# A change to a kernel

A Trainium2 kernel in raw Bass. Each change is traced through the code before it is run; then its result is given, and at the end why.

## The inputs

From the reference program:

~~~python
D_MODEL = 1024
BATCH = 1
SEQ = 256
DEPTH = 2
GRID_W = 64
CTX_LEN = 256
N_BRANCH = 3
BRANCH_W = 1024
Q_BLOCK = 128
EPS = 1e-6
ROPE_BASE = 10000.0
NEG_INF = -1e30
MLA_HEADS = 8
MLA_NOPE = 64
MLA_ROPE = 32
MLA_V = 128
MLA_Q_RANK = 384
MLA_KV_RANK = 256
DIFF_HEADS = 8
DIFF_HD = 64
DIFF_V = 2 * DIFF_HD
SWA_HEADS = 16
SWA_KV_HEADS = 4
SWA_GROUP = SWA_HEADS // SWA_KV_HEADS
SWA_HD = 64
WINDOW = 128
IN_SPLITS = (MLA_Q_RANK, MLA_KV_RANK, MLA_ROPE,
             DIFF_HEADS * 2 * DIFF_HD, DIFF_HEADS * 2 * DIFF_HD, DIFF_HEADS * DIFF_V,
             SWA_HEADS * SWA_HD, SWA_KV_HEADS * SWA_HD, SWA_KV_HEADS * SWA_HD,
             N_BRANCH * BRANCH_W, N_BRANCH * D_MODEL)
D_IN = sum(IN_SPLITS)
DEPTH_2 = 4
N_MIXERS = 3
CHUNK = 128
A_WIDTH = 2 * D_MODEL
A_GROUPS = 8
A_GROUP_DIM = A_WIDTH // A_GROUPS
HEAD_DIM = 128
B_HEADS = D_MODEL // HEAD_DIM
B_PATTERNS = ((128, 1), (512, 4), (2048, 16))
N_B_GROUPS = len(B_PATTERNS)
B_WIDTH = B_HEADS * HEAD_DIM
def setup_inputs(seed=0):
    out = dict(first_inputs(seed))
    for name, value in second_inputs(seed + 1).items():
        if name != "x":
            out[name + "_2"] = value
    return out
def setup_inputs(seed=0):
    import zlib
    import numpy as np
    out = dict(_drawn_inputs(seed))
    spreads = {}
    factors = {'b_mod': 3.304,
     'norm_g': 3.666,
     'mla_q_norm': 8.0,
     'mla_kv_norm': 8.0,
     'diff_subln': 6.383,
     'swa_sink': 8.0,
     'b_q_gain_2': 5.345,
     'b_k_gain_2': 6.35}
    for name, (base, spread) in spreads.items():
        noise = np.random.default_rng([zlib.crc32(name.encode()), seed]).standard_normal(out[name].shape)
        drawn = base * np.exp(spread * noise) if base else spread * noise
        out[name] = __import__('jax').numpy.asarray(drawn.astype(out[name].dtype))
    for name, factor in factors.items():
        out[name] = (out[name] * factor).astype(out[name].dtype)
    return out
~~~

## The kernel

This version passes the check below. Parts that the changes do not touch are left out, as marked.

~~~python
import math
from contextlib import ExitStack
import concourse.bass as bass
import numpy as np
from concourse import mybir
F32 = mybir.dt.float32
F32R = mybir.dt.float32r
ALU = mybir.AluOpType
ACT = mybir.ActivationFunctionType
AX_X = mybir.AxisListType.X
P = 128
D = 1024
KD = D // P
CTX_TILES = (0, 1)
# ... lines 15 to 29 left out
PART_SLOTS = 4
# ... lines 31 to 44 left out
SUMMED = ((0, 4), (0, 5), (1, 0), (1, 1), (1, 2), (1, 3), (1, 4), (1, 5))
# ... lines 46 to 54 left out
def summed_sides(l, j):
    return (1,) if l and j > 3 else (0, 1)
# ... lines 57 to 60 left out
    def sem(self, name):
        if name not in self.sems:
            self.sems[name] = self.ctx.enter_context(self.nc.semaphore(name))
        return self.sems[name]
    def up(self, name, key=None):
        self.count[name] = self.count.get(name, 0) + 1
        self.seen[name, key] = (name, self.count[name])
        return self.sem(name), 1
# ... lines 69 to 72 left out
    def at(self, name, key=None):
        if not self.known:
            return self.sem(name), 1
        other, value = self.known[name, key]
        if other == "emptied":
            return self.emptied(value)
        return self.sem(other), value
# ... lines 80 to 85 left out
    def filled(self, key):
        b, n = self.bank(key)
        return self.sem(f"bank{b}_filled"), n
    def emptied(self, key):
        b, n = self.bank(key)
        return self.sem(f"bank{b}_emptied"), n
    def empties(self, key):
        return self.sem(f"bank{self.bank(key)[0]}_emptied"), 1
class Unit:
    def __init__(self, kind, key, tiles, left, src, rows, col, width, **more):
        self.kind, self.key, self.tiles, self.left, self.width = kind, key, tiles, left, width
# ... lines 97 to 100 left out
        self.at = []
        self.riders = []
        self.pfirst = self.plast = None
def plan():
    steps, chunks, to_split = [], [], []
# ... lines 106 to 110 left out
    def place(u):
        u.pfirst = len(to_split)
        for n, chunk in enumerate(u.chunks):
            u.at.append(len(chunks))
            if u.kind != "mod":
                to_split.append(len(chunks))
            chunks.append(chunk)
            if u.key in CARRIERS and n % 2:
                sums, m = riding.pop(0)
                sums.at.append(len(chunks))
                u.riders.append((n, sums, m))
                chunks.append(sums.chunks[m])
        u.plast = len(to_split) - 1
# ... lines 124 to 129 stand in the diff
        steps[n] = ("gemm", steps[n][1], before)
    steps.append(("condition",))
    steps.append(("norm", 0, ALL_TILES))
    for l in (0, 1):
# ... lines 134 to 171 left out
        def finish(r):
            if r:
                gemm("z", ("z", l, r, 0), qt, ("h", l), w_in, D, OFF_Z + D * r, 512, j=0, l=l, r=r, tail=(l, r, qt))
# ... lines 175 to 182 stand in the diff
                     across=l == 0)
            if r == 2:
                steps.append(("gates", l, (0, 1) if l == 0 else (1,)))
# ... lines 186 to 192 left out
        for name, col, tiles in (("dq", OFF_DQ, qt), ("dk", OFF_DK, ALL_TILES)):
            for j in range(2):
                gemm("rope", (name, l, j), tiles, ("h", l), w_in, D, col + 512 * j, 512, j=j, name=name,
                     pool="wide" if j else "turn4")
# ... lines 197 to 225 left out
            gemm("update", ("o", l, j), qt, ("acc", l), ("w_out", l), D, 512 * j, 512, j=j, l=l, by_tile=renewing)
# ... lines 227 to 229 left out
        kind, j = i % 3, i // 3
# ... lines 231 to 278 left out
                gemm("add", ("x2", i, q), LAT_TILES, ("by",), ("b_w_out_2", j), D, 512 * q, 512, j=q, by_tile=q == 0)
# ... lines 280 to 306 left out
    return CTX_TILES if t in CTX_TILES else ALL_TILES
# ... lines 308 to 311 left out
def program(nc, dram, out, known):
    ctx = ExitStack()
    with ctx:
        S = Signals(nc, ctx, known)
        steps, chunks, to_split = plan()
        units = [s[1] for s in steps if s[0] == "gemm"]
        top = [(nc.sbuf_base + 63) // 64 * 64]
        def place(name, shape, dt=F32, at=None):
            size = 4 * int(np.prod(shape[1:]))
            where = top[0] if at is None else at
            if at is None:
                top[0] += (size + 31) // 32 * 32
            return nc.alloc_sbuf_tensor_at(name, shape, dt, offset=where)
# ... lines 325 to 343 left out
        KH = place("k_high", [P, 8, 512], F32R, at=R + K16)
# ... lines 345 to 352 left out
        KL_K = place("k_low_by_k", [P, 4, 512], F32R, at=R + K16 + K16 // 2)
# ... lines 354 to 365 left out
        XN = place("x_normed", [P, 4, D], at=R + 3 * K16)
# ... lines 367 to 376 left out
        JUNK = place("squares_junk", [P, 2, D], at=R)
        U = place("a_u", [P, 2, 2048], at=R)
        VV = place("a_v", [P, 2, 2048], at=R + K16)
        WIDEH = place("wide_high", [P, 16, 256], F32R, at=R + 2 * K16)
# ... lines 381 to 391 left out
        XC = place("c_x", [P, 2, 2048], at=R)
# ... lines 393 to 399 stand in the diff
        SMASK = place("tril", [P, 1, P])
        VCOL = place("vec_cols", [P, NVEC])
        VCOL2 = place("vec2_cols", [P, NVEC2])
        CCOL = place("cond_cols", [P, 2 * KD])
        COND = place("cond", [P, KD, 2])
        SIGC = place("cond_sigmoid", [P, KD, 2])
# ... lines 406 to 411 stand in the diff
# ... lines 412 to 421 left out
        STAT = place("stats", [P, 3, 32])
# ... lines 423 to 426 left out
        banks = [ctx.enter_context(nc.psum_tensor(f"bank{b}", [P, 512], F32)) for b in range(8)]
        POOL = {"wide": (0, 1, 2, 3), "turn": (4, 5), "out": (6, 7), "turn4": (4, 5, 6, 7), "out_turned": (6,), "back": (7,)}
        def mod_sums(l, j):
            if SUMMED.index((l, j)) % 2 == 0:
                return PTS[:, 0:1024].rearrange("p (s n) -> p s n", s=2)
            return SUMS_X if (l, j) in ((0, 5), (1, 3)) else SUMS_V
        def stage(n):
            return STG[:, 512 * (n % 4):512 * (n % 4) + 512]
# ... lines 435 to 441 left out
        def ps(key):
            return banks[S.bank(key)[0]]
# ... lines 444 to 561 left out
        def rotating(key):
            st = stage(turning_no[key])
            return st[:, 0:256], st[:, 256:512]
        def parted(u, b, lat):
# ... lines 566 to 573 stand in the diff
            if l:
                return [(rows, QH[:, h, cols], QL_LAT[:, h, :])]
            return [(rows, QH[:, h, cols], (QL_ACC if name == "dq" else QL_X)[:, h, cols])]
# ... lines 577 to 587 left out
        def _(sp):
            def rows(name, src, at, count, which):
# ... lines 590 to 607 left out
            sp.dma_start(IDENT[:, :], dram["k_ident"]).then_inc(S.sem("ident_landed"), 16)
# ... lines 609 to 617 left out
                    sp.dma_start(out[0, P * (t - 2):P * (t - 2) + P, cols], X[:, t, cols]).then_inc(S.sem("stored"), 16)
# ... lines 619 to 625 stand in the diff
                load(ROWS[at:at + count, which, :], src, "rows_landed")
            def mix_maps(l, qt):
# ... lines 628 to 633 left out
                for n, (t, h) in enumerate(todo):
                    nk = P * len(key_tiles(t))
                    p0, p1 = stage(n)[:, 0:nk], spare(n)[:, 0:nk]
                    if n + 1 < len(todo):
                        weight(n + 1, *todo[n + 1])
# ... lines 639 to 644 stand in the diff
                def spread(dst, src):
                    pool.dma_start(dst, src).then_inc(S.sem(f"rot_landed{l}"), 16)
                spread(KH[rows, 1:8, :], KH[rows, 0:1, :].to_broadcast([ROT, 7, 512]))
# ... lines 648 to 703 left out
            for t in ALL_TILES:
# ... lines 705 to 716 stand in the diff
            for t in ALL_TILES:
                x = dram["ctx"] if t in CTX_TILES else dram["x"]
# ... lines 719 to 726 stand in the diff
            load(BMASK[:, :, :], dram["k_b_mask"].rearrange("g p f -> p g f"), "b_mask_landed")
# ... lines 728 to 735 left out
            pool.wait_ge(*S.filled(("turn", "acc", 1, KD - 1)))
# ... lines 737 to 748 left out
            pool.wait_ge(S.sem("tables_landed"), 16 * 4)
        @block.tensor
        def _(pe):
# ... lines 752 to 757 left out
            def take(pool, key):
                b = POOL[pool][turns[pool] % len(POOL[pool])]
                turns[pool] += 1
                if uses[b]:
                    pe.wait_ge(*S.nth(f"bank{b}_emptied", uses[b]))
                uses[b] += 1
                S.use_bank(key, b, uses[b])
                return b
            def fills(b):
                return S.up(f"bank{b}_filled")
            def once(event):
                sem, value = event
                if (str(sem), value) not in waited:
                    waited.add((str(sem), value))
                    pe.wait_ge(sem, value)
# ... lines 773 to 833 left out
            def gemm(u, turned):
# ... lines 835 to 861 left out
                for n, (src, k0, kt, col, width) in enumerate(u.chunks):
# ... lines 863 to 881 left out
                    for t in u.tiles:
# ... lines 883 to 902 left out
                        if n == len(u.chunks) - 1:
                            mm.then_inc(*fills(b))
                            if t == u.tiles[-1]:
                                S.same("w_used", c, f"bank{b}_filled")
                        elif t == u.tiles[-1]:
# ... lines 908 to 913 stand in the diff
                last = u.width // P - 1
# ... lines 915 to 989 left out
            def turn(key, parts, pool="turn", after=()):
                for event in after:
                    once(S.at(*event))
                b = take(pool, key)
                for src, col in parts:
                    p, m = src.shape
                    mm = pe.transpose(banks[b][0:m, col:col + p], src, IDENT[0:p, 0:p])
                mm.then_inc(*fills(b))
# ... lines 998 to 1011 left out
            def modulation(l, j):
                if l or j > 3:
                    sum_up(l, j)
                elif j > 1:
                    select(l, j, "wide")
                    if j == 3:
                        for k in (6, 7):
# ... lines 1019 to 1031 stand in the diff
                b = take(pool, ("turn", "mod", l, j))
                for f in range(4):
                    mm = pe.matmul(banks[b][:, 2 * f:2 * f + 2], MODROW[0:98, P * (f % 2):P * (f % 2) + P],
                                   SEL[0:98, f // 2, :], start=True, stop=True)
                mm.then_inc(*fills(b))
# ... lines 1037 to 1041 left out
            def renewed(p):
                s, k, _, _ = side_piece(p)
# ... lines 1044 to 1065 left out
                          [(("turn", "c", l, k), [(MC[:, t, P * k:P * k + P], P * t) for t in tiles], "turn4",
                            [("c_normed", (l, part))]) for k in C_PIECES[part]])
                if part == "kv":
                    rot = slice(QR + KVR - NOPE, QR + KVR + ROT)
                    turn_late(3, [(("turn", "rot", l), [(MC[:, t, rot], P * t) for t in tiles], "turn4",
                                   [("k_rot", l)])])
            def turn_qk(u):
                width, pieces = qk_parts(u)
                for t in u.tiles:
                    once(S.at("staged", (u.key, t)))
                    st = stage(stage_no[u.key, t])
                    turn(("turn", u.key, t), [(st[:, width * n:width * n + width], P * n) for n in range(pieces)],
                         "turn4")
            def qk_ready(l, r, t, h):
                if r == 0:
                    once(S.at("q_parted", (l, items(l, 0, LAT_TILES if l else ALL_TILES).index((t, h - h % 2)))))
                    once(S.at("k_parted", (l, h // 2)))
                    once((S.sem(f"rot_landed{l}"), 16 * (6 if l else 2)))
                    return
                q, k = {1: ((("dq", l, h // 4), h % 4), (("dk", l, h // 4), h % 4)),
# ... lines 1086 to 1091 stand in the diff
                        once(S.emptied((("ukv", l, h // 2), "ctx" if kt in CTX_TILES else "lat")))
                        continue
                    once(S.emptied(({1: ("dv", l, h // 4), 2: ("sv", l)}[r], kt)))
# ... lines 1095 to 1200 left out
                                             for k in range(4 * half, 4 * half + 4)])
# ... lines 1202 to 1217 stand in the diff
# ... lines 1218 to 1221 left out
            def a_mix(i, j):
# ... lines 1223 to 1226 left out
                for t in LAT_TILES:
                    for g in range(0, 8, 2):
# ... lines 1229 to 1232 left out
                        mm.then_inc(*fills(b))
# ... lines 1234 to 1309 left out
            def c_pool(q):
# ... lines 1311 to 1313 left out
                for h in range(2):
# ... lines 1315 to 1321 left out
                    mm.then_inc(*fills(b))
            def store():
                pass
# ... lines 1325 to 1335 stand in the diff
                todo[step[0]](*step[1:])
        @block.scalar
        def _(act):
# ... lines 1339 to 1348 left out
            def link(ins):
                ins.then_inc(*S.up("scalar_step"))
                act.wait_ge(*S.nth("scalar_step", S.count["scalar_step"]))
            def prepare(upto):
                while prepared[0] < min(upto, len(to_split)):
                    n = prepared[0]
                    c = to_split[n]
                    _, _, kt, _, width = chunks[c]
                    raw, landed = landing(c)
                    act.wait_ge(*landed)
                    act.wait_ge(*S.at("w_used", to_split[n - PART_SLOTS] if n >= PART_SLOTS else last_in_part[n]))
                    nc.scalar.activation(WH[:, n % PART_SLOTS, 0:kt, 0:width], raw[:, 0:kt, 0:width],
                                         ACT.Copy).then_inc(*S.up("w_high", c))
                    prepared[0] += 1
# ... lines 1363 to 1368 left out
            def gemm(u, turned):
# ... lines 1370 to 1380 left out
                if u.key == ("o", 0, 1):
                    renew(u)
# ... lines 1383 to 1389 stand in the diff
                    if turned:
# ... lines 1391 to 1398 left out
            def rotate(u):
                blocks = u.width // P
                scale = q_scale(u) or 1.0
                for b in range(blocks + 1):
                    if b < blocks:
                        key = (u.key, b)
                        n = turning_no[key]
                        swapped, _ = rotating(key)
                        act.wait_ge(*S.filled(key))
                        if u.tiles[0] in CTX_TILES:
                            for rows, hi, _ in parted(u, b, False):
                                nc.scalar.activation(hi, ps(key)[rows, 0:256], ACT.Copy, scale=scale)
                        if n >= 4:
# ... lines 1412 to 1426 stand in the diff
                    act.wait_ge(*S.filled(("turn",) + mods[-1]))
                mods.append(key)
                nc.scalar.copy(MODROW[0:98, :], ps((key, 0))[0:98, 0:256]).then_inc(*S.empties((key, 0)))
# ... lines 1430 to 1679 left out
                    high(("turn", "rot", l), KH[NOPE:MQ, 0, :], ps(("turn", "rot", l))[NOPE:MQ, :])
            def turn_qk(u):
                for n in range(len(u.tiles)):
                    turn_piece(u, n)
            def turn_piece(u, n):
                width, pieces = qk_parts(u)
                for t in u.tiles[n:n + 1]:
# ... lines 1687 to 1691 left out
                    cols = slice(P * t, P * t + P)
                    j = u.more["j"]
                    nc.scalar.mul(QT[0:MQ, 4 * j:4 * j + 4, cols], src, SCALE[0]).then_inc(*S.empties(key))
            def attend_first(l, r, qt):
                load_table(ACT.Exp)
                attend(l, r, qt, 0, FIRST)
            def attend(l, r, qt, start=FIRST, stop=None):
                todo = items(l, r, qt)
                ring = 4 if r == 1 else 6
# ... lines 1701 to 1794 left out
            def gates(l, kinds):
                for s in kinds:
                    for j in range(2):
                        key = ("gate", l, s, j)
                        act.wait_ge(*S.filled(key))
                        nc.scalar.copy(gate(l, s, j), halves(ps(key)[:, :])).then_inc(*S.empties(key))
            def final_norm():
                act.wait_ge(*S.at("variance", "final"))
# ... lines 1803 to 1810 stand in the diff
                    act.wait_ge(*S.filled(key))
                    nc.scalar.copy(WST[:, 4 * h:4 * h + 4, :],
# ... lines 1813 to 1818 left out
            def turn_wide(i, q):
                for h in range(2):
                    k = 4 * q + 2 * h
                    key = ("turn", "wide", i, k // 2)
                    if i == 2:
                        act.wait_ge(*S.filled(key))
                        for n in range(2):
                            col = VEC2["c_scale"] + k + n
                            last = nc.scalar.activation(WIDEH[:, k + n, :], ps(key)[:, 256 * n:256 * n + 256],
                                                        ACT.Identity, scale=VCOL2[:, col:col + 1])
                        last.then_inc(*S.up("turned_high", key))
# ... lines 1830 to 1866 left out
            def store():
                pass
            by_key = {u.key: u for u in units}
# ... lines 1870 to 1880 stand in the diff
                todo[step[0]](*step[1:])
        @block.vector
        def _(dve):
# ... lines 1884 to 1886 left out
            by_key = {u.key: u for u in units}
            modulated = set()
            carried = {sums.at[m] - 1: (sums.at[m], sums, m) for u in units for _, sums, m in u.riders}
            def link(ins):
                ins.then_inc(*S.up("vector_step"))
                dve.wait_ge(*S.nth("vector_step", S.count["vector_step"]))
            def prepare(upto):
                while prepared[0] < min(upto, len(to_split)):
                    c = to_split[prepared[0]]
                    _, _, kt, _, width = chunks[c]
                    dve.wait_ge(*S.at("w_high", c))
                    s = prepared[0] % PART_SLOTS
                    raw, _ = landing(c)
                    if prepared[0] < PART_SLOTS:
                        dve.wait_ge(*S.at("w_used", last_in_part[PART_SLOTS + prepared[0]]))
                    v.tensor_tensor(WL[:, s, 0:kt, 0:width], raw[:, 0:kt, 0:width],
                                    WH[:, s, 0:kt, 0:width].bitcast(F32), ALU.subtract).then_inc(*S.up("w_low", c))
                    prepared[0] += 1
                    if c in carried:
                        add_modulation(*carried[c])
            def add_modulation(c, sums, m):
# ... lines 1908 to 1910 left out
                if m == 0:
                    dve.wait_ge(*S.at("cond"))
                    for r in (0, 1):
# ... lines 1914 to 1920 stand in the diff
                    for s in sides:
                        part, scale = mod_sums(l, j)[:, s, :], COND[:, k, s:s + 1]
                        if k == 0:
                            ins = v.tensor_scalar(part, raw[:, kk, :], scale, None, ALU.mult)
                        else:
                            dve.wait_ge(*S.at("mod_step", (l, j, s, k - 1)))
                            ins = v.scalar_tensor_tensor(out=part, in0=raw[:, kk, :], scalar=scale, in1=part,
# ... lines 1928 to 1932 left out
            def low(key, dst, src, hi, scale=None):
                dve.wait_ge(*S.at("turned_high", key))
                if scale is None:
                    ins = v.tensor_tensor(dst, src, hi.bitcast(F32), ALU.subtract)
                else:
                    ins = v.scalar_tensor_tensor(out=dst, in0=src, scalar=scale, in1=hi.bitcast(F32),
                                                 op0=ALU.mult, op1=ALU.subtract)
                ins.then_inc(*S.empties(key))
            def gemm(u, turned):
# ... lines 1942 to 1947 left out
                if u.key == ("o", 0, 1):
                    renew(u)
# ... lines 1950 to 1956 stand in the diff
# ... lines 1957 to 1961 left out
# ... lines 1962 to 1994 stand in the diff
                    kind = u.kind
                    j = u.more.get("j")
                    cols = slice(512 * j, 512 * j + 512) if j is not None else None
                    if kind == "mla_kv":
                        if t == "keys":
                            l = u.more["l"]
                            dve.wait_ge(*S.at("turned_high", key))
                            for m in range(2):
                                h = 2 * j + m
                                lo = mla_k_low(l, h, slice(0, NOPE), 512)
                                hi, k_all = KH[0:NOPE, h, :], src[NOPE * m:NOPE * m + NOPE, :]
                                if l and h > 3:
                                    hi, k_all = halves(hi), halves(k_all)
                                ins = v.tensor_tensor(lo, k_all, hi.bitcast(F32), ALU.subtract)
# ... lines 2009 to 2134 left out
                v.tensor_tensor(gain, gain, VCOL[:, VEC["final_norm"]:VEC["final_norm"] + KD],
                                ALU.mult).then_inc(*S.up("final_gain"))
            def condition():
# ... lines 2138 to 2141 left out
                for half in range(2):
                    ins = v.tensor_tensor(SEL[:, half, :], IDENT[:, 32 * half:32 * half + 2],
# ... lines 2144 to 2148 left out
            def lambda_sums():
                dve.wait_ge(S.sem("small_landed"), 16 * 10)
                dve.wait_ge(S.sem("tables_landed"), 16 * 4)
                link(v.tensor_tensor(LAMP[:, :, :, :], LAMV[:, :, 0::2, :], LAMV[:, :, 1::2, :], ALU.mult))
                v.tensor_reduce(LAMS[:, :, :], LAMP[:, :, :, :], AX_X, ALU.add).then_inc(*S.up("lam_sums"))
# ... lines 2154 to 2163 left out
            def modulation(l, j):
# ... lines 2165 to 2178 stand in the diff
                        a = VEC["norm_g"] + 4 * half
                        g = VCOL[:, a:a + 4].unsqueeze(2).to_broadcast([P, 4, 2])
                        v.scalar_tensor_tensor(out=HA[:, 0, 4 * half:4 * half + 4, :],
                                               in0=MODV[:, 0, KD + 4 * half:KD + 4 * half + 4, :], scalar=1.0, in1=g,
                                               op0=ALU.add, op1=ALU.mult).then_inc(*S.up("h_affine", (0, half)))
                if l and all((l, q) in modulated for q in range(4)) and ("h", l) not in modulated:
                    modulated.add(("h", l))
                    g = VCOL[:, VEC["norm_g"] + KD * l:VEC["norm_g"] + KD * l + KD].unsqueeze(2).to_broadcast([P, KD, 2])
                    v.scalar_tensor_tensor(out=HA[:, l, :, :], in0=MODV[:, l, KD:2 * KD, :], scalar=1.0, in1=g,
                                           op0=ALU.add, op1=ALU.mult).then_inc(*S.up("h_affine", l))
            def deviation(l, tiles):
# ... lines 2190 to 2193 left out
                v.tensor_scalar(STAT[:, 1, a:b], STAT[:, 0, a:b], 1.0 / D, EPS, ALU.mult,
                                ALU.add).then_inc(*S.up("variance", l))
# ... lines 2196 to 2456 left out
            def turn_y(l, r, qt):
                a = P * qt[0]
                for k in range(KD):
# ... lines 2460 to 2463 left out
                    low(key, YL[:, k, a:512], ps(key)[:, a:512], YH[:, k, a:512],
                        scale=VCOL[:, col:col + 1] if r == 1 else None)
            def turn_acc(l, qt, half):
# ... lines 2467 to 2469 left out
                for k in range(4 * half, 4 * half + 4):
                    key = ("turn", "acc", l, k)
                    if l == 0:
                        dve.wait_ge(*S.at("turned_high", key))
                        v.tensor_tensor(AL[:, k, :], ACC_T[:, k, :], AH_G[:, k, :].bitcast(F32),
                                        ALU.subtract).then_inc(*S.up("acc_split", k))
                        continue
# ... lines 2477 to 2490 stand in the diff
                dve.wait_ge(S.sem("b_mask_landed"), 16 * 8)
                for q in range(KD // 2):
# ... lines 2493 to 2501 left out
            def mask_spatial(i):
# ... lines 2503 to 2605 left out
            def store():
                pass
# ... lines 2608 to 2618 stand in the diff
                todo[step[0]](*step[1:])
# ... lines 2620 to 2667 left out
    _, known = built(None)
    nc, _ = built(known)
    r = _run(nc, [arrays], core_ids=[0])
    return r.results[0]["out_0_dram"]
~~~

## The check

Each version is built for the chip and then run in the instruction-level simulator with its race detector on. The run must end, and the outputs must be finite and agree with the reference within bounds. A version can fail by a data race, a semaphore race, a deadlock, NaN or inf, wrong values, a read of memory that it has not written, or a refusal by the build. The simulator fills memory that was never written with NaN and refuses most reads of bytes that still belong to an earlier tile.

## Change 1, to the kernel above

~~~diff
--- before.py
+++ after.py
@@ -124,6 +124,8 @@
         steps.append(("gemm", u, None))
         if u.riders and u.riders[-1][2] == len(u.riders[-1][1].chunks) - 1:
             steps.append(("modulation",) + u.riders[-1][1].key[1:])
+        if u.kind == "rope":
+            steps.append(("rotate", u))
         return u
     def with_turn(before):
         n = max(n for n, step in enumerate(steps) if step[0] == "gemm")
@@ -175,8 +177,6 @@
             gemm("z", ("z", l, r, 1), qt, ("h", l), w_in, D, OFF_Z + D * r + 512, 512, j=1, l=l, r=r,
                  tail=None if r else (l, r, qt))
             for j in range(2):
-                if r == 2 and j == 1:
-                    steps.append(("gate_diagonals", l, (0, 1) if l == 0 else (1,)))
                 if j == 1:
                     steps.append(("turn_y", l, r, qt))
                 gemm("gm", ("gm", l, r, j), qt, ("h", l), w_in, D, OFF_GM + D * r + 512 * j, 512, j=j,
@@ -393,7 +393,6 @@
         YC = place("c_y", [P, 2, 2048], at=R + K16)
         MT = place("c_pool_matrix", [P, 4, 384], at=R + 4 * K16)
         IDENT = place("ident", [P, P])
-        ONES = place("ones", [P, P])
         CSH = place("rope_hd", [P, 2, 256])
         CSM = place("rope_mla", [P, 2, 2, 32])
         CSB = place("rope_b", [P, 2, 2, 32])
@@ -406,6 +405,7 @@
         UNUSED = place("table_results", [P, 32])
         MODV = place("mod_cols", [P, 2, 24, 2])
         HA = place("h_scale", [P, 2, KD, 2])
+        MODR = place("mod_reduced", [P, 4, 2])
         LAMV = place("lam_rows", [P, 2, 4, 64], at=R)
         LAMP = place("lam_products", [P, 2, 2, 64], at=R + 2048)
         LAMS = place("lam_sums", [P, 2, 2])
@@ -566,8 +566,8 @@
             l, name, j = u.key[1], u.more["name"], u.more["j"]
             cols = slice(256, 512) if lat else slice(0, 256)
             if name == "sk":
-                return [(slice(64 * m, 64 * m + 64), KH[64 * d:64 * d + 64, 2 * b + m, cols],
-                         KL_K[64 * d:64 * d + 64, 2 * b + m, cols]) for m in range(2) for d in range(2)]
+                return [(slice(64 * m, 64 * m + 64), KH[64 * m:64 * m + 64, 2 * b + m, cols],
+                         KL_K[64 * m:64 * m + 64, 2 * b + m, cols]) for m in range(2)]
             h, rows = 4 * j + b, slice(0, P)
             if name == "dk":
                 return [(rows, KH[:, h, cols], k_low(l, 1, h, 1, cols).rearrange("p a c -> p (a c)"))]
@@ -619,7 +619,7 @@
             sp.wait_ge(S.sem("stored"), 64)
         @block.gpsimd
         def _(pool):
-            nc.gpsimd.memset(ONES[:, :], 1.0).then_inc(*S.up("ones"))
+            by_key = {u.key: u for u in units}
             def load(dst, src, name):
                 pool.dma_start(dst, src).then_inc(S.sem(name), 16)
             def rows(name, src, at, count, which):
@@ -639,6 +639,38 @@
                     pool.wait_ge(*S.at("map_scaled", (l, t, h)))
                     nc.gpsimd.tensor_tensor(p0, p0, p1, ALU.add).then_inc(*S.up("maps_mixed", (l, t, h)))
                     S.same("probs", (l, 1, t, h), "maps_mixed")
+            def rotate(key):
+                u = by_key[key]
+                blocks = u.width // P
+                for b in range(blocks + 1):
+                    if b < blocks:
+                        key = (u.key, b)
+                        swapped, rotated = rotating(key)
+                        pool.wait_ge(*S.at("halves_swapped", key))
+                        nc.gpsimd.tensor_tensor(swapped, swapped, CSH[:, 1, :], ALU.mult).then_inc(*S.up("sines", key))
+                        pool.wait_ge(*S.at("sines", key))
+                        pool.wait_ge(*S.emptied(key))
+                        nc.gpsimd.tensor_tensor(rotated, rotated, swapped, ALU.add).then_inc(*S.up("rotated", key))
+                    if b:
+                        key = (u.key, b - 1)
+                        _, rotated = rotating(key)
+                        pool.wait_ge(*S.at("lat_high", key))
+                        parts = parted(u, b - 1, True)
+                        if len(parts) > 1:
+                            pool.wait_ge(*S.at("rotated", (u.key, min(b, blocks - 1))))
+                        for rows, hi, lo in parts:
+                            ins = nc.gpsimd.tensor_tensor(lo, rotated[rows, :], hi.bitcast(F32), ALU.subtract)
+                        ins.then_inc(*S.up("rope_parted", key))
+                        if len(parts) > 1:
+                            pool.wait_ge(*S.at("rope_parted", key))
+            def spread_keys(l):
+                for b in range(2):
+                    pool.wait_ge(*S.at("rope_parted", (("sk", l), b)))
+                    for m in range(2):
+                        own, other = slice(64 * m, 64 * m + 64), slice(64 - 64 * m, 128 - 64 * m)
+                        for part in (KH, KL_K):
+                            pool.dma_start(part[other, 2 * b + m, :],
+                                           part[own, 2 * b + m, :]).then_inc(S.sem(f"keys_spread{l}"), 16)
             def spread_rotated(l):
                 rows = slice(NOPE, MQ)
                 pool.wait_ge(*S.at("rot_split", l))
@@ -705,12 +737,21 @@
                 for j in range(2):
                     pool.wait_ge(*S.emptied((("t", 0, 0, j), t)))
             load(acc_spill, ACC_T[:, :, :].rearrange("p k n -> p (k n)"), "acc_saved")
+            pool.wait_ge(S.sem("tables_landed"), 16 * 4)
+            pool.wait_ge(S.sem("acc_saved"), 16)
+            for name in ("dq", "dk"):
+                for j in range(2):
+                    rotate((name, 0, j))
             mix_maps(0, ALL_TILES)
             for m in range(2):
                 pool.wait_ge(*S.filled(("s", 0, 1, ALL_TILES[-1], DH - 1, m)))
             pool.wait_ge(S.sem("acc_saved"), 16)
             load(ACC_T[:, :, :].rearrange("p k n -> p (k n)"), acc_spill, "acc_back")
             load_window(0, ALL_TILES)
+            rotate(("sk", 0))
+            spread_keys(0)
+            for j in range(2):
+                rotate(("sq", 0, j))
             sliding(0, ALL_TILES)
             for h in (SH - 2, SH - 1):
                 pool.wait_ge(*S.filled(("s", 0, 2, ALL_TILES[-1], h, 0)))
@@ -719,8 +760,15 @@
                 load(X[:, t, :], x[0, P * (t % 2):P * (t % 2) + P, :], f"x{t}_back")
             spread_rotated(1)
             part_queries(1, LAT_TILES)
+            for name in ("dq", "dk"):
+                for j in range(2):
+                    rotate((name, 1, j))
             mix_maps(1, LAT_TILES)
             load_window(1, LAT_TILES)
+            rotate(("sk", 1))
+            spread_keys(1)
+            for j in range(2):
+                rotate(("sq", 1, j))
             sliding(1, LAT_TILES)
             for h in (SH - 2, SH - 1):
                 pool.wait_ge(*S.filled(("s", 1, 2, LAT_TILES[-1], h, 0)))
@@ -908,6 +956,8 @@
                             mm.then_inc(*S.up("w_used", c))
                 if turned and not turns_inside(u):
                     turn_qk(turned)
+            def rotate(u):
+                pass
             def gemm_turned(u):
                 open_banks = {}
                 a = P * u.tiles[0]
@@ -1019,13 +1069,9 @@
                             turn(*h_piece(0, k, "out"))
             def sum_up(l, j):
                 pe.wait_ge(*S.at("mod_summed", (l, j)))
-                once(S.at("ones"))
-                b = take("turn", ("turn", "mod", l, j))
-                for f in range(4):
-                    for s in summed_sides(l, j):
-                        mm = pe.matmul(banks[b][:, 2 * f + s:2 * f + s + 1], mod_sums(l, j)[:, s, P * f:P * f + P],
-                                       ONES[:, 0:1], start=True, stop=True)
-                mm.then_inc(*fills(b))
+                for s in summed_sides(l, j):
+                    turn(("turn", "mod", l, j, s), [(mod_sums(l, j)[:, s, P * f:P * f + P], P * f) for f in range(4)],
+                         {(1, 0): "out", (1, 1): "out", (1, 4): "out", (1, 5): "wide"}.get((l, j), "turn"))
             def select(l, j, pool):
                 once(S.emptied((("mod", l, j), 0)))
                 once(S.at("selection"))
@@ -1086,6 +1132,8 @@
                         2: ((("sq", l, h // 8), h % 8 // 2), (("sk", l), h // 8))}[r]
                 once(S.at("rope_parted", q))
                 once(S.at("rope_parted", k))
+                if r == 2:
+                    once((S.sem(f"keys_spread{l}"), 16 * 8))
             def values_ready(l, r, t, h):
                 for kt in key_tiles(t):
                     if r == 0:
@@ -1202,16 +1250,12 @@
             def gates(l, kinds):
                 for s in kinds:
                     for j in range(2):
-                        pe.wait_ge(*S.at("diag", (l, s, j)))
-                        once(S.at("ones"))
-                        b = take("out", ("gate", l, s, j))
-                        n = 2 * s + j
-                        pe.matmul(banks[b][:, :], ONES[:, :], stage(n), start=True, stop=True).then_inc(*fills(b))
+                        f = 2 * KD + 4 * j
+                        turn(("gate", l, s, j), [(MODV[:, l, f + q, s:s + 1].to_broadcast([P, P]), P * q)
+                                                 for q in range(4)], "out", [("mod_cols", (l, 4 + j))])
             def final_norm():
                 pass
             def mask_spatial(i):
-                pass
-            def gate_diagonals(l, kinds):
                 pass
             def spatial(i):
                 pe.wait_ge(*S.at("ws_masked", i))
@@ -1325,11 +1369,11 @@
             todo = dict(gemm=gemm, vectors=vectors, condition=condition, modulation=modulation, norm=norm, small=small,
                         lambda_sums=lambda_sums,
                         renew_ctx=renew_ctx, renew_lat=renew_lat, split_h=split_h, turn_h2=turn_h2, mla_norm=mla_norm, turn_c=turn_c,
-                        turn_qk=turn_qk,
+                        turn_qk=turn_qk, rotate=rotate,
                         attend_first=attend_first, attend=attend, head_norm=head_norm, turn_y=turn_y,
                         head_squares=head_squares,
                         turn_acc=turn_acc, b_first=b_first,
-                        gate_diagonals=gate_diagonals, gates=gates, final_norm=final_norm, mask_spatial=mask_spatial,
+                        gates=gates, final_norm=final_norm, mask_spatial=mask_spatial,
                         spatial=spatial, a_norm=a_norm, a_mix=a_mix, turn_wide=turn_wide, b_attend=b_attend,
                         turn_b=turn_b, c_pool=c_pool, store=store)
             for step in steps:
@@ -1383,7 +1427,6 @@
                     return
                 prepare(u.plast + PART_SLOTS)
                 if u.kind == "rope":
-                    rotate(u)
                     return
                 for n, t in enumerate(u.tiles):
                     take_out(u, t)
@@ -1412,15 +1455,18 @@
                             act.wait_ge(*S.at("rope_parted", turning[n - 4]))
                         for q in range(4):
                             a, other = 32 * q, 32 * (q ^ 1)
-                            last = nc.scalar.copy(swapped[a:a + 32, :], ps(key)[other:other + 32, 256:512])
+                            last = nc.scalar.activation(swapped[a:a + 32, :], ps(key)[other:other + 32, 256:512],
+                                                        ACT.Copy, scale=scale)
                         last.then_inc(*S.up("halves_swapped", key))
                     if b:
                         key = (u.key, b - 1)
                         _, rotated = rotating(key)
                         act.wait_ge(*S.at("rotated", key))
                         for rows, hi, _ in parted(u, b - 1, True):
-                            last = nc.scalar.activation(hi, rotated[rows, :], ACT.Copy, scale=scale)
+                            last = nc.scalar.copy(hi, rotated[rows, :])
                         last.then_inc(*S.up("lat_high", key))
+                    if b == 2:
+                        prepare(u.plast + PART_SLOTS + 1)
             def take_modulation(key):
                 act.wait_ge(*S.filled((key, 0)))
                 if mods:
@@ -1803,8 +1849,6 @@
                 nc.scalar.activation(STAT[:, 1, 2:4], STAT[:, 1, 2:4], ACT.Sqrt).then_inc(*S.up("deviation", "final"))
             def mask_spatial(i):
                 pass
-            def gate_diagonals(l, kinds):
-                pass
             def spatial(i):
                 for h in range(2):
                     key = ("turn", "ws", i, h)
@@ -1870,11 +1914,11 @@
             todo = dict(gemm=gemm, vectors=vectors, condition=condition, modulation=modulation, norm=norm, small=small,
                         lambda_sums=lambda_sums,
                         renew_ctx=renew_ctx, renew_lat=renew_lat, split_h=split_h, turn_h2=turn_h2, mla_norm=mla_norm, turn_c=turn_c,
-                        turn_qk=turn_qk,
+                        turn_qk=turn_qk, rotate=rotate,
                         attend_first=attend_first, attend=attend, head_norm=head_norm, turn_y=turn_y,
                         head_squares=head_squares,
                         turn_acc=turn_acc, b_first=b_first,
-                        gate_diagonals=gate_diagonals, gates=gates, final_norm=final_norm, mask_spatial=mask_spatial,
+                        gates=gates, final_norm=final_norm, mask_spatial=mask_spatial,
                         spatial=spatial, a_norm=a_norm, a_mix=a_mix, turn_wide=turn_wide, b_attend=b_attend,
                         turn_b=turn_b, c_pool=c_pool, store=store)
             for step in steps:
@@ -1914,7 +1958,8 @@
                         if (l, j) in SUMMED[4 * r:4 * r + 2]:
                             dve.wait_ge(*S.at("pt_used", (0, r, len(items(0, r, ALL_TILES)) - 1)))
                     if SUMMED.index((l, j)) > 1:
-                        dve.wait_ge(*S.filled(("turn", "mod") + SUMMED[SUMMED.index((l, j)) - 2]))
+                        before = SUMMED[SUMMED.index((l, j)) - 2]
+                        dve.wait_ge(*S.filled(("turn", "mod") + before + (1,)))
                 sides = summed_sides(l, j)
                 for kk in range(KT):
                     k = KT * m + kk
@@ -1950,7 +1995,6 @@
                     return
                 prepare(u.plast + PART_SLOTS)
                 if u.kind == "rope":
-                    rotate(u)
                     return
                 for n, t in enumerate(u.tiles):
                     take_out(u, t)
@@ -1962,33 +2006,27 @@
                 if u.key in before_norm:
                     prepare(u.plast + PART_SLOTS + 1)
             def rotate(u):
-                blocks = u.width // P
                 scale = q_scale(u)
-                def part(key, src, lat):
-                    for rows, hi, lo in parted(u, key[1], lat):
-                        if scale is None:
-                            ins = v.tensor_tensor(lo, src[rows, :], hi.bitcast(F32), ALU.subtract)
-                        else:
-                            ins = v.scalar_tensor_tensor(out=lo, in0=src[rows, :], scalar=scale, in1=hi.bitcast(F32),
-                                                         op0=ALU.mult, op1=ALU.subtract)
-                    return ins
                 if u.key[0] == "dq" and u.key[1] == 0:
                     dve.wait_ge(S.sem("acc_saved"), 16)
-                for b in range(blocks + 1):
-                    if b < blocks:
-                        key = (u.key, b)
-                        swapped, rotated = rotating(key)
-                        dve.wait_ge(*S.at("halves_swapped", key))
-                        if u.tiles[0] in CTX_TILES:
-                            part(key, ps(key)[:, 0:256], False)
-                        v.tensor_tensor(rotated, ps(key)[:, 256:512], CSH[:, 0, :], ALU.mult).then_inc(*S.empties(key))
-                        link(v.tensor_tensor(swapped, swapped, CSH[:, 1, :], ALU.mult))
-                        v.tensor_tensor(rotated, rotated, swapped, ALU.add).then_inc(*S.up("rotated", key))
-                    if b:
-                        key = (u.key, b - 1)
-                        _, rotated = rotating(key)
-                        dve.wait_ge(*S.at("lat_high", key))
-                        part(key, rotated, True).then_inc(*S.up("rope_parted", key))
+                for b in range(u.width // P):
+                    key = (u.key, b)
+                    _, rotated = rotating(key)
+                    dve.wait_ge(*S.at("halves_swapped", key))
+                    for rows, hi, lo in parted(u, b, False) if u.tiles[0] in CTX_TILES else ():
+                        if scale is None:
+                            v.tensor_tensor(lo, ps(key)[rows, 0:256], hi.bitcast(F32), ALU.subtract)
+                        else:
+                            v.scalar_tensor_tensor(out=lo, in0=ps(key)[rows, 0:256], scalar=scale, in1=hi.bitcast(F32),
+                                                   op0=ALU.mult, op1=ALU.subtract)
+                    if scale is None:
+                        ins = v.tensor_tensor(rotated, ps(key)[:, 256:512], CSH[:, 0, :], ALU.mult)
+                    else:
+                        ins = v.scalar_tensor_tensor(out=rotated, in0=ps(key)[:, 256:512], scalar=scale, in1=CSH[:, 0, :],
+                                                     op0=ALU.mult, op1=ALU.mult)
+                    ins.then_inc(*S.empties(key))
+                    if b == 2:
+                        prepare(u.plast + PART_SLOTS + 1)
             def take_out(u, t):
                 for key in ((u.key, t),):
                     src = ps(key)
@@ -2165,14 +2203,24 @@
                 key = ("turn", "mod", l, j)
                 if (l, j) == (0, 3):
                     prepare(1)
-                dve.wait_ge(*S.filled(key))
                 f = VEC["b_mod"] + 24 * l + 4 * j
                 sides = slice(summed_sides(l, j)[0], 2)
                 bias = VCOL[:, f:f + 4].unsqueeze(2).to_broadcast([P, 4, 2])
                 cols = MODV[:, l, 4 * j:4 * j + 4, :]
-                v.tensor_tensor(cols[:, :, sides], ps(key)[:, 0:8].rearrange("p (f s) -> p f s", s=2)[:, :, sides],
-                                bias[:, :, sides], ALU.add).then_inc(*S.empties(key))
-                dve.wait_ge(*S.emptied(key))
+                if (l, j) in SUMMED:
+                    for s in summed_sides(l, j):
+                        dve.wait_ge(*S.filled(key + (s,)))
+                        v.tensor_reduce(MODR[:, :, s], ps(key + (s,))[:, :].rearrange("p (f k) -> p f k", f=4), AX_X,
+                                        ALU.add).then_inc(*S.empties(key + (s,)))
+                        dve.wait_ge(*S.emptied(key + (s,)))
+                    v.tensor_tensor(cols[:, :, sides], MODR[:, :, sides], bias[:, :, sides],
+                                    ALU.add).then_inc(*S.up("mod_cols", (l, j)))
+                    dve.wait_ge(*S.at("mod_cols", (l, j)))
+                else:
+                    dve.wait_ge(*S.filled(key))
+                    v.tensor_tensor(cols[:, :, sides], ps(key)[:, 0:8].rearrange("p (f s) -> p f s", s=2)[:, :, sides],
+                                    bias[:, :, sides], ALU.add).then_inc(*S.empties(key))
+                    dve.wait_ge(*S.emptied(key))
                 modulated.add((l, j))
                 for half in range(2) if l == 0 else ():
                     if j == half + 2:
@@ -2477,14 +2525,6 @@
                     low(key, AL[:, k, a:512], ps(key)[:, a:512], AH[:, k, a:512])
             def gates(l, kinds):
                 pass
-            def gate_diagonals(l, kinds):
-                for s in kinds:
-                    for j in range(2):
-                        st = stage(2 * s + j)
-                        for q in range(4):
-                            f = 2 * KD + 4 * j + q
-                            ins = v.tensor_scalar(st[:, P * q:P * q + P], IDENT[:, :], MODV[:, l, f, s:s + 1], None, ALU.mult)
-                        ins.then_inc(*S.up("diag", (l, s, j)))
             def final_norm():
                 deviation("final", LAT_TILES)
                 link(v.tensor_copy(RSTD[:, :], STAT[:, 2, 2:4]))
@@ -2608,11 +2648,11 @@
             todo = dict(gemm=gemm, vectors=vectors, condition=condition, modulation=modulation, norm=norm, small=small,
                         lambda_sums=lambda_sums,
                         renew_ctx=renew_ctx, renew_lat=renew_lat, split_h=split_h, turn_h2=turn_h2, mla_norm=mla_norm, turn_c=turn_c,
-                        turn_qk=turn_qk,
+                        turn_qk=turn_qk, rotate=rotate,
                         attend_first=attend_first, attend=attend, head_norm=head_norm, turn_y=turn_y,
                         head_squares=head_squares,
                         turn_acc=turn_acc, b_first=b_first,
-                        gate_diagonals=gate_diagonals, gates=gates, final_norm=final_norm, mask_spatial=mask_spatial,
+                        gates=gates, final_norm=final_norm, mask_spatial=mask_spatial,
                         spatial=spatial, a_norm=a_norm, a_mix=a_mix, turn_wide=turn_wide, b_attend=b_attend,
                         turn_b=turn_b, c_pool=c_pool, store=store)
             for step in steps:
~~~

### Trace

1. Hunks in order.
 - Plan: a `("rotate", u)` step follows each rope gemm, after any modulation step.
 - `gate_diagonals` steps and `ONES` go. `MODR` [P,4,2] arrives.
 - `parted` for "sk" writes only matching halves.
 - Pool: `memset(ONES)` goes; `rotate`, `spread_keys` and their calls arrive, with `sines`, `rotated`, `rope_parted` and `keys_spread{l}`.
 - PE: `sum_up` becomes transposes, one bank per side; `qk_ready` waits for `keys_spread`; `gates` transposes broadcast `MODV` columns.
 - ACT: the scale moves into the swap; one extra `prepare`.
 - DVE: `rotate` keeps the PSUM work; `modulation` reduces banks into `MODR`; `mod_cols` arrives.

2. Space: 512 bytes per partition of `ONES` leave and 32 of `MODR` arrive, so the total shrinks.

3. Pool operands. `swapped`, `rotated`, `CSH`, `hi` and `lo` all come from SBUF placements; `ps(key)` stays on ACT and DVE. GpSimd therefore never touches PSUM, which the Trainium skill forbids it. `CSH` is a table; `pool.wait_ge(S.sem("tables_landed"), 16 * 4)` precedes the first rotation.

4. Rotation, trip b=0. ACT waits for `filled`, writes the context `hi` and then four scaled swaps; the last increments `halves_swapped`. DVE waits for that, writes context `lo`, and writes `rotated`, incrementing `empties`. Pool multiplies `swapped`, waits for its own `sines`, then for `emptied(key)`, and adds. Is the sum read before DVE wrote it? `S.emptied(key)` is that DVE instruction's increment, so no. The result is s·x·cos + (s·x swapped)·sin, equal to the old scaling at the end; for keys `scale` is 1.0 on ACT and absent on DVE.

5. Middle trip b=2 of four. Pool adds block 2, then waits for `lat_high` of block 1. ACT made that after `rotated` of block 1. Pool writes `lo` and increments `rope_parted`. Can the engines cycle? ACT at b=2 issues swap 2 before waiting for `rotated` 1. Pool's block-1 sum was issued in its trip b=1, before its wait for `lat_high` 0, whose own inputs are earlier. In this trip DVE's rotation work needs only `halves_swapped`. No cycle. On the last trip b=4, only the parted half runs, and `min(b, blocks - 1)` is 3, already reached.

6. Stage ring. Could ACT overwrite `swapped`, or DVE `rotated`, while Pool reads block n-4? ACT waits for `rope_parted` of `turning[n - 4]`, now Pool's last read of both halves, and DVE follows ACT through `halves_swapped`. Ordered.

7. Sliding keys. For b=0,1 and m=0,1, rows 64m of the source go to rows 64m of `KH` and `KL_K`; the copies fill the other half. Old code wrote d=0 and d=1 with the same data, so the contents match. DMAs: 2·2·2 = 8, giving 128 = `16 * 8`, the PE's wait. Do the copies see the context columns 0 to 255? ACT wrote `hi` before `halves_swapped`, and DVE wrote `lo` before `emptied`; Pool passed both before `rope_parted`. The DMA waits for `rope_parted` explicitly. The full count means all data landed, as the Trainium skill's DMA page states.

8. Could the copies overwrite differential keys still read by PE? In layer 0 Pool has waited for the last `("s", 0, 1, ...)` banks. In layer 1, ACT's new `hi` writes to the same KH slots follow its own attention work, and `lat_high` carries that order to Pool. The full attention body is left out, but no new earlier path is printed.

9. Pool program order. `mix_maps` sits between the differential and the sliding rotations; a sliding gemm during differential attention would block. `KH` holds both sets of keys in the same slots, so sliding ropes cannot precede the end of that attention. The exact step lines are left out.

10. Modulation. `turn` gives out[m, 128f+p] = sums[p, 128f+m]; reducing the 128 p's gives `MODR[m, f, s]`, the value the ones-matmul formed. DVE waits for each side's bank, and for `emptied` after each reduce, so the following add reads finished data. For one-sided entries, only index 1 is written and read. The reuse wait on `before + (1,)` names the later of the two PE fills; PE finishes in order, so side 0 is done.

11. Bank question: modulation now stands before `rotate`. Rope banks are emptied by DVE in `rotate`, so a modulation taking a bank that the gemm before it has filled would hang: DVE waits for PE's transpose, PE for the bank. Which units carry the last rider is in `CARRIERS`, left out. For dq and dk, `j=0` uses turn4, `j=1` wide; the new table sends (1,5) to "wide" and (1,0), (1,1), (1,4) to "out", which separates them if only (1,5) ends on a turn4 unit. No printed line shows a clash, though this cannot be closed fully.

12. Gates. Old: ones times diagonal. New: transpose of a [P,1] column broadcast to [P,P] gives column p equal to `MODV[p]` in every row, the same matrix. f = 16+4j matches `4 * (4 + j)`. The (l,4) and (l,5) entries are all in `SUMMED`, so `mod_cols` exists; for l=1 only s=1 is used and written.

13. Extra `prepare(plast + 5)`: the last index is plast+4, needing `w_used` of chunk plast, already signalled by the gemm. For "sk" there are two blocks, so DVE never reaches `b == 2`, while ACT does; DVE catches up at its next prepare. ACT at b=2 needs no DVE preparation. A rider taken earlier could wait for `pt_used`; the carriers are left out.

14. Weighing. Data paths and counts agree. The riskiest new access is the key copy, closed by `rope_parted` and `keys_spread`. The remaining doubt is a hang from modulation banks or Pool order, with no printed cycle. The forecast is a pass.

Verdict before the run: it passes the check (chance of passing: 70 in 100).

### Result

The version failed with a data race.

~~~text
RaceCondition: Single-core race (core 0)
WRITE(stage_56) without proper synchronization with prior op READ(stage_56) which is Pool instruction #302, but this WRITE is only synchronized with Pool instructions through #301.
Prior Instruction I-1993 :  PL TensorTensor wait:S[lat_high]>=41 out=[dt.float32r@k_low_by_acc_69_set+1280:[[2048, 128], [1, 256]]] in=[dt.float32@stage_56_set+256:[[3072, 128], [1, 256]], dt.float32@k_high_61_set+3328:[[4096, 128], [1, 256]]] op=AluOpType.subtract  update:S[rope_parted]++1
Current Instruction I-18936 : ACT Activation wait:S[neg_max]>=177 out=[dt.float32@stage_56_set:[[3072, 128], [1, 512]], dt.float32@row_sums_130_set:[[64, 128], [1, 1]]] in=[dt.float32@bank4_set:[[512, 128], [1, 512]], dt.float32@neg_max_129_set:[[64, 128], [1, 1]], 1, 0] func=ActivationFunctionType.Exp  update:S[bank4_emptied]++1
~~~

## Trying a fix

The read is Pool's low-part subtraction for block 2 of ("dk", 1, 1): 26 blocks of layer 0 and 14 of layer 1 precede it, hence lat_high 41 and, as 40 % 4 = 0, stage(0). Pool #301 is the sum of block 3, the last Pool work ACT awaits in `rotate`; #302 follows it. The write is ACT's Exp, likely the first item of attention (1, 1). Its scores need head 0, so only `rope_parted` of unit ("dk", 1, 0). Formerly DVE parted before producing neg_max; moving this to Pool lost that order. Step 6 covers only rope following rope. ACT needs each unit's last `rope_parted` before leaving `rotate`. A wait there also guards the unit's last block and the sliding units, and assumes nothing about left-out attention steps.

~~~diff
--- before.py
+++ after.py
@@ -1468,4 +1468,5 @@
                     if b == 2:
                         prepare(u.plast + PART_SLOTS + 1)
+                act.wait_ge(*S.at("rope_parted", (u.key, blocks - 1)))
             def take_modulation(key):
                 act.wait_ge(*S.filled((key, 0)))
~~~

Pool executes in order, so the last `rope_parted` of a unit covers all its stage reads, and every later ACT write follows them. The wait closes no cycle: Pool's remaining parts need only `rotated` and `lat_high`, both issued before it. No count or space changes. A second fault in the rest of layer 1, such as the gates, could still have been hidden, but the layer 0 counterparts have likely run, so a pass is favoured. Chance of passing: 77 in 100.

The patched version passed the check.

The run confirms that ACT's missing order was the fault; the patched version was not run on a chip. The patch cures it but orders more than needed: it waits after every rope unit, giving up overlap of ACT's next work with Pool's last parting. Between rope units the `turning[n - 4]` wait already guards the ring, provided that no left-out step writes the stages there, so waiting only after ("dk", l, 1) and ("sq", l, 1) would likely do.

That DVE produces `neg_max` is a guess at left-out lines. "Pool's remaining parts need only `rotated` and `lat_high`" is false for "sk": Pool also waits for its own `rope_parted`. That adds no cycle.

## Why change 1 failed

The deciding rule comes from the message: a write must be ordered after the last read of its bytes, and a wait covers Pool's work only up to the instruction whose increment it counts. The Trainium skill agrees that engines synchronise only through semaphores. Before the change DVE parted ahead of its attention work on one in-order queue, which likely gave ACT this order. A chip could be harmed (not run): head 6's low part would be taken from probabilities.

The trace in hindsight. Step 6 went wrong by its scope. It closed with "ACT waits for `rope_parted` of `turning[n - 4]`" and "Ordered", which holds only for a later rotation in the ring. The last four blocks before attention meet no such wait before the attention writes, and ACT's waits for `rotated` cover Pool's parting of blocks 0 and 1 only, not of 2 and 3. No step asked who writes the stages next. `mix_maps` prints the answer: `p0, p1 = stage(n)[:, 0:nk], spare(n)[:, 0:nk]`, the probabilities in the same slots. Step 8 asked about attention order for the key stores alone. The removed DVE `part` likely carried the old order, by left-out lines, and was not credited; the patched version puts a wait in its place.

Step 5 also slipped: `min(b, blocks - 1)` is evaluated only where `len(parts) > 1`, printed for "sk" with two blocks, so it is 1, not 3.

To carry over. When a change moves the last reader of a shared staging ring to another engine, check the ring's next user after the loop as well as the in-loop reuse wait. An order that the old engine's queue gave for free must then come from a wait, either one already there that covers the moved read or a new one.
